# A change to a kernel

A Trainium2 kernel in raw Bass. Each change is traced through the code before it is run; then its result is given, and at the end why.

## The inputs

From the reference program:

~~~python
D_MODEL = 2048
BATCH = 1
SEQ = 256
DEPTH = 1
MLA_HEADS = 8
MLA_Q_RANK = 512
MLA_KV_RANK = 256
MLA_NOPE_DIM = 128
MLA_ROPE_DIM = 64
MLA_V_DIM = 128
MLA_QK_DIM = MLA_NOPE_DIM + MLA_ROPE_DIM
MLA_Q_BLOCK = 128
MOBA_HEADS = 8
MOBA_HEAD_DIM = 128
MOBA_BLOCK = 256
MOBA_TOPK = 3
MOBA_Q_CHUNK = 32
MLA_WIDTH = MLA_HEADS * MLA_V_DIM
MOBA_WIDTH = MOBA_HEADS * MOBA_HEAD_DIM
MIX_WIDTH = MLA_WIDTH + MOBA_WIDTH
IN_SPLITS = (MLA_Q_RANK, MLA_KV_RANK, MLA_ROPE_DIM, MOBA_WIDTH, MOBA_WIDTH, MOBA_WIDTH)
IN_PROJ_DIM = sum(IN_SPLITS)
FFN_DIM = 5632
ROPE_THETA = 10000.0
NORM_EPS = 1e-6
NEG_INF = -1e30
kernel_name = "hymba_mla_moba_macaron_block"
_drawn_inputs = setup_inputs
def setup_inputs(seed: int = 0) -> dict:
    key = jax.random.key(seed)
    ks = jax.random.split(key, 24)
    def w(k, fan_in, fan_out):
        return jax.random.normal(k, (DEPTH, fan_in, fan_out), jnp.float32) * fan_in ** -0.5
    def g(k, n):
        return 1.0 + 0.02 * jax.random.normal(k, (DEPTH, n), jnp.float32)
    return {
        "x": jax.random.normal(ks[0], (BATCH, SEQ, D_MODEL), jnp.float32),
        "ffn1_pre_g": g(ks[1], D_MODEL),
        "ffn1_w_gate": w(ks[2], D_MODEL, FFN_DIM),
        "ffn1_w_up": w(ks[3], D_MODEL, FFN_DIM),
        "ffn1_w_down": w(ks[4], FFN_DIM, D_MODEL),
        "ffn1_post_g": g(ks[5], D_MODEL),
        "mix_pre_g": g(ks[6], D_MODEL),
        "w_in": w(ks[7], D_MODEL, IN_PROJ_DIM),
        "mla_q_norm_g": g(ks[8], MLA_Q_RANK),
        "mla_kv_norm_g": g(ks[9], MLA_KV_RANK),
        "mla_w_uq": w(ks[10], MLA_Q_RANK, MLA_HEADS * MLA_QK_DIM),
        "mla_w_ukv": w(ks[11], MLA_KV_RANK, MLA_HEADS * (MLA_NOPE_DIM + MLA_V_DIM)),
        "mla_out_g": g(ks[12], MLA_WIDTH),
        "moba_out_g": g(ks[13], MOBA_WIDTH),
        "w_out": w(ks[14], MIX_WIDTH, D_MODEL),
        "mix_post_g": g(ks[15], D_MODEL),
        "ffn2_pre_g": g(ks[16], D_MODEL),
        "ffn2_w_gate": w(ks[17], D_MODEL, FFN_DIM),
        "ffn2_w_up": w(ks[18], D_MODEL, FFN_DIM),
        "ffn2_w_down": w(ks[19], FFN_DIM, D_MODEL),
        "ffn2_post_g": g(ks[20], D_MODEL),
    }
def setup_inputs(seed=0):
    import zlib
    import numpy as np
    out = dict(_drawn_inputs(seed))
    spreads = {}
    factors = {'ffn1_pre_g': 3.056,
     'ffn1_post_g': 4.423,
     'mla_q_norm_g': 6.387,
     'mla_kv_norm_g': 4.056,
     'mla_out_g': 22.667,
     'moba_out_g': 21.73,
     'mix_post_g': 10.629,
     'ffn2_pre_g': 19.875,
     'ffn2_post_g': 35.069}
    for name, (base, spread) in spreads.items():
        noise = np.random.default_rng([zlib.crc32(name.encode()), seed]).standard_normal(out[name].shape)
        drawn = base * np.exp(spread * noise) if base else spread * noise
        out[name] = __import__('jax').numpy.asarray(drawn.astype(out[name].dtype))
    for name, factor in factors.items():
        out[name] = (out[name] * factor).astype(out[name].dtype)
    return out
~~~

## The kernel

This version passes the check below. Parts that the changes do not touch are left out, as marked.

~~~python
from collections import namedtuple
from contextlib import ExitStack
import numpy as np
import concourse.bass as bass
from concourse import mybir
P = 128
TILES = 2
TOKENS = P * TILES
D = 2048
DC = D // P
FFN = 5632
FB = 256
N_FB = FFN // FB
FC = FFN // P
HEADS = 8
HD = 128
ROPE = 64
Q_RANK, KV_RANK = 512, 256
QC, KVC = Q_RANK // P, KV_RANK // P
BANK = 512
RAW = 4
PIECE = 2048
EPS = 1e-6
MASKED = -1e30
MOBA_SCALE = float(HD) ** -0.5
MLA_SCALE = float(HD + ROPE) ** -0.5
IN_BLOCKS, UQ_BLOCKS, UKV_BLOCKS, OUT_BLOCKS = 8, 4, 4, 4
LAT = KV_RANK + ROPE
UQ_WIDTH = 2 * (HD + ROPE)
GU1 = 0
DOWN1 = GU1 + 4 * N_FB
# ... lines 32 to 38 stand in the diff
HALF = FC // 2
B_GU1 = 0
B_IN = B_GU1 + N_FB
B_UQ = B_IN + IN_BLOCKS
B_UKV = B_UQ + UQ_BLOCKS
B_OUT = B_UKV + UKV_BLOCKS
# ... lines 45 to 48 left out
T_QK = T_CQ + 1
T_UQ = T_QK + 4
T_UKV = T_UQ + UQ_BLOCKS
T_GU2 = T_UKV + UKV_BLOCKS
K_GU1 = T_GU1
K_QK, K_UQ, K_UKV, K_GU2 = T_QK - 1, T_UQ - 1, T_UKV - 1, T_GU2 - 1
G_Q, G_KV = 4 * DC, 4 * DC + QC
G_ROWS = 4 * DC + QC + KVC
MOBA_TAB, MLA_TAB = 3 * HD // 2, 3 * ROPE // 2
(R_PRE1, R_POST1, R_PRE_MIX, R_KV, R_Q, R_MOBA, R_MLA, R_POST_MIX, R_PRE2, R_POST2) = range(10)
# ... lines 59 to 64 left out
def piece(first, i=0, step=0):
    return Piece(first + step * i, first % RAW, first // RAW + (step // RAW) * i, first % 2)
def build_layer(nc, x, xT_in, stream, gains, post_gains, rope, out):
    ctx = ExitStack()
    with ctx:
        def sb(name, shape, dt=F32, stack=ctx):
            return stack.enter_context(nc.sbuf_tensor(name, shape, dt))
        def sem(name):
            return ctx.enter_context(nc.semaphore(name))
        rows = sb("rows", [P, TILES, D])
        raw = sb("raw", [P, RAW, PIECE])
        w_hi = sb("w_hi", [P, 2, PIECE], F32R)
        w_lo = sb("w_lo", [P, 2, PIECE], F32R)
        gain_row = sb("gain_row", [P, D])
        ident = sb("ident", [P, P])
        mask = sb("mask", [P, 2 * P])
        gain_in = sb("gain_in", [G_ROWS, P])
        gain = sb("gain", [P, G_ROWS])
        tab = sb("tab", [P, TILES, MOBA_TAB + MLA_TAB])
        probs = sb("probs", [P, 2, 3 * P])
        sumsq = sb("sumsq", [P, TILES, 4])
        var = sb("var", [P, 10, TILES])
        rs = sb("rs", [P, 10, TILES])
        minus_half = sb("minus_half", [P, TILES])
        peak = sb("peak", [P, 2, TILES])
        shift = sb("shift", [P, 2, TILES])
        total = sb("total", [P, 2, TILES])
        rtotal = sb("rtotal", [P, 2, TILES])
        with ExitStack() as s:
            act_hi = sb("act_hi", [P, DC, TOKENS], F32R, s)
            act_lo = sb("act_lo", [P, DC, TOKENS], F32R, s)
        q2T = sb("q2T", [P, HEADS, TOKENS])
        k2T = sb("k2T", [P, HEADS, TOKENS])
        q2pT = sb("q2pT", [ROPE, HEADS, TOKENS])
# ... lines 99 to 104 stand in the diff
        k2pT = sb("k2pT", [ROPE, TOKENS])
        tab_r = sb("tab_r", [P, TILES, MOBA_TAB])
# ... lines 107 to 118 left out
            xT = sb("xT", [P, DC, TOKENS], F32, s)
# ... lines 120 to 123 left out
        masked = sb("masked", [P, 2, 3 * P])
        probsT = sb("probsT", [P, 2, 3 * P])
        sb("lat_pad", [P, 128])
        turn_in = sb("turn_in", [P, TILES, BANK])
        rot_a = sb("rot_a", [P, BANK])
# ... lines 129 to 131 left out
        banks = ctx.enter_context(nc.psum_tensor("banks", [P, 8, BANK], F32))
# ... lines 133 to 137 left out
        raw_landed = [sem(f"raw_landed{s}") for s in range(RAW)]
# ... lines 139 to 143 left out
        hi_ready = sem("hi_ready")
        lo_ready = sem("lo_ready")
        hid_hi_ready = sem("hid_hi_ready")
        piece_used = sem("piece_used")
        tile0_done = sem("tile0_done")
        rows_ready = sem("rows_ready")
        quad_turned = sem("quad_turned")
        act_hi_ready = sem("act_hi_ready")
        act_ready = sem("act_ready")
        squared = sem("squared")
        var_ready = sem("var_ready")
        rs_ready = sem("rs_ready")
        silu_ready = sem("silu_ready")
        taken = sem("taken")
        turned = sem("turned")
        kept = sem("kept")
        tab_scaled = sem("tab_scaled")
        rot_step = sem("rot_step")
# ... lines 162 to 168 stand in the diff
        shifted = sem("shifted")
        probs_ready = sem("probs_ready")
        probs_turned = sem("probs_turned")
        probs_kept = sem("probs_kept")
        head_ready = sem("head_ready")
        totalled = sem("totalled")
        head_out = sem("head_out")
        x_dram = x.rearrange("b (t p) d -> p (b t) d", p=P)
        out_dram = out.rearrange("b (t p) d -> p (b t) d", p=P)
        def cut(t, slot, chunks, width):
            return t[:, slot, 0:chunks * width].rearrange("p (c n) -> p c n", c=chunks)
        def result(block, t):
            return banks[:, 2 * (block % 2) + t, :]
        def tile_of(t):
            return slice(t * P, (t + 1) * P)
        def quarter(k):
# ... lines 185 to 196 stand in the diff
            def raw_free(pc):
                if not (isinstance(pc.index, int) and pc.index < RAW):
                    sp.wait_ge(lo_ready, pc.index - RAW + 1)
            def load(pc, width=PIECE):
                raw_free(pc)
                sp.dma_start(raw[:, pc.slot, 0:width], stream[:, bass.ds(pc.index, 1), 0:width]
                             .rearrange("p o n -> p (o n)")).then_inc(raw_landed[pc.slot], 16)
            def load_from(first, end):
                with sp.Fori(0, (end - first) // RAW) as i:
                    for n in range(RAW):
                        load(piece(first + n, i, RAW))
# ... lines 208 to 216 stand in the diff
                load(piece(IN + n), 4 * LAT)
            load_from(IN + 4, IN + 12)
            load_gain_row(1, 4)
# ... lines 220 to 227 stand in the diff
            for k in range(4):
                for t in range(TILES):
                    sp.wait_ge(rows_ready, 24 + 2 * k + t + 1)
                    sp.dma_start(out_dram[:, t, quarter(k)], rows[:, t, quarter(k)]).then_inc(stored, 16)
            sp.wait_ge(stored, 16 * 4 * TILES)
# ... lines 233 to 269 left out
        def _(act):
            def take_high(pc, width=PIECE):
                act.wait_ge(raw_landed[pc.slot], 16 * (pc.fills + 1))
                if not (isinstance(pc.index, int) and pc.index < 2):
                    act.wait_ge(piece_used, pc.index - 1)
                nc.scalar.activation(w_hi[:, pc.split, 0:width], raw[:, pc.slot, 0:width], ACT.Copy)\
                  .then_inc(hi_ready, 1)
            def turn_high(turn, k):
                if turn == 0:
                    act.wait_ge(xT_landed[k], 16)
                else:
# ... lines 281 to 287 stand in the diff
                if squares[0]:
                    act.wait_ge(squared, squares[0])
                nc.scalar.activation(scratch, of, ACT.Square, accum_out=sumsq[:, tile, col:col + 1])\
                  .then_inc(squared, 1)
                squares[0] += 1
# ... lines 293 to 295 left out
            def silu_block(stage, b):
                first = B_GU1 if stage == GU1 else B_GU2
                if not (isinstance(b, int) and b == 0):
                    act.wait_ge(taken, 2 * first + 2 * b)
                job = R_PRE1 if stage == GU1 else R_PRE2
                return first, job
            def gate(stage, b, parity):
                first, job = silu_block(stage, b)
                for t in range(TILES):
                    nc.scalar.activation(silu[:, t, :], result(parity, t)[:, 0:FB], ACT.Silu,
                                         scale=rs[:, job, t:t + 1]).then_inc(silu_ready, 1)
            def keep_hidden(stage, b):
                first = T_GU1 if stage == GU1 else T_GU2
                act.wait_ge(turned, first + b + 1)
# ... lines 310 to 323 stand in the diff
                take_high(piece(stage + 3))
                act.wait_ge(rs_ready, (R_PRE1 if stage == GU1 else R_PRE2) + 1)
# ... lines 326 to 394 left out
            def mix_in():
# ... lines 396 to 409 left out
                nc.scalar.copy(k2pT[:, :], banks[0:ROPE, 7, 0:TOKENS]).then_inc(kept, 1)
# ... lines 411 to 417 left out
                with act.Fori(0, 2) as n:
                    for e in range(2):
                        for i in range(4):
                            take_high(piece(IN + 12 + 4 * e + i, n, 8))
# ... lines 422 to 471 stand in the diff
                        act.wait_ge(tile0_done, FC + n + 1)
                    else:
# ... lines 474 to 485 stand in the diff
                    square_out(n - 1)
                    take_high(piece(OUT + 4 * n + 2))
                    take_high(piece(OUT + 4 * n + 3))
                take_high(piece(GU2))
                square_out(OUT_BLOCKS - 1)
                take_high(piece(GU2 + 1))
# ... lines 492 to 497 stand in the diff
            gate_up(GU1, 0)
            down(GU1, DOWN1)
# ... lines 500 to 510 left out
        def _(dve):
            def take_low(pc, width=PIECE):
                dve.wait_ge(hi_ready, pc.index + 1)
                nc.vector.tensor_tensor(w_lo[:, pc.split, 0:width], raw[:, pc.slot, 0:width],
                                        w_hi[:, pc.split, 0:width], ALU.subtract).then_inc(lo_ready, 1)
            def turn_low(turn, k):
                for j in range(4):
                    c = 4 * k + j
# ... lines 519 to 526 stand in the diff
                    dve.wait_ge(turned, turns + b)
                for t in range(TILES):
                    dve.wait_ge(silu_ready, b * 2 + (2 * turns_before(stage) + t + 1))
                    nc.vector.scalar_tensor_tensor(
                        out=hid[:, t, :], in0=result(parity, t)[:, FB:], scalar=rs[:, job, t:t + 1],
                        in1=silu[:, t, :], op0=ALU.mult, op1=ALU.mult).then_inc(taken, 1)
            def turns_before(stage):
                return 0 if stage == GU1 else N_FB
            def add_residual(job, turn, second_piece=None):
                for k in range(4):
                    for t in range(TILES):
                        if k == 0 and t == 0:
                            dve.wait_ge(rs_ready, job + 1)
                            dve.wait_ge(y_scaled, scaled_parts[job])
                        nc.vector.scalar_tensor_tensor(
                            out=rows[:, t, quarter(k)], in0=scaled[:, t, quarter(k)], scalar=rs[:, job, t:t + 1],
                            in1=rows[:, t, quarter(k)], op0=ALU.mult, op1=ALU.add).then_inc(rows_ready, 1)
                    if turn is not None and k >= 1:
                        turn_low(turn, k - 1)
                    if turn is not None and k == 1:
                        take_low(*second_piece)
                if turn is not None:
# ... lines 549 to 556 stand in the diff
                multiply_hidden(stage, 0, 0)
                take_low(piece(stage + 6))
# ... lines 559 to 565 left out
            def take_low_down(pc, n, hid_base):
                dve.wait_ge(hi_ready, pc.index + 1)
# ... lines 568 to 685 left out
            def split_q2(j):
                dve.wait_ge(piece_used, UQ + j + 1)
                dve.wait_ge(turned, T_UQ + j)
                for t in range(TILES):
                    if t == 1:
                        dve.wait_ge(taken, 2 * (B_UQ + j) + 1)
# ... lines 692 to 695 left out
                    a, b, to = rotate(to, of[:, :, HD:].rearrange("p h (a d) -> p h a d", a=2),
                                      tab_q[:, t, :], 2, ROPE // 2)
# ... lines 698 to 707 stand in the diff
                                            of[:, :, 0:HD], rs[:, R_KV, t:t + 1], None, ALU.mult)
                    nc.vector.tensor_scalar(v2[:, t, 2 * j * HD:(2 * j + 2) * HD].rearrange("p (h n) -> p h n", h=2),
                                            of[:, :, HD:], rs[:, R_KV, t:t + 1], None, ALU.mult).then_inc(taken, 1)
            def latent_up():
                uq_width = QC * 2 * (HD + ROPE)
                dve.wait_ge(rs_ready, R_Q + 1)
                for t in range(TILES):
                    nc.vector.tensor_scalar(tab_q[:, t, :], tab[:, t, MOBA_TAB:], rs[:, R_Q, t:t + 1],
                                            None, ALU.mult).then_inc(tab_scaled, 1)
# ... lines 717 to 720 left out
                split_q2(0)
                take_low(piece(UQ + 2), uq_width)
# ... lines 723 to 780 stand in the diff
                    take_low(piece(OUT + 4 * n + 1))
                    scale_out(n - 1)
# ... lines 783 to 786 left out
            def scale_out(n):
                for t in range(TILES):
# ... lines 789 to 801 stand in the diff
            scale_down(1, 4)
            add_residual(R_POST1, 1, (piece(IN + 1), 4 * LAT))
            mix_in()
            latent_up()
# ... lines 806 to 811 stand in the diff
            add_residual(R_POST2, None)
        @block.tensor
        def _(pe):
            def three_passes(out_ap, hi, lo, rhs_hi, rhs_lo, start, stop, chain=False):
                nc.tensor.matmul(out_ap, hi, rhs_hi, start=start, stop=False, skip_group_check=chain)
                nc.tensor.matmul(out_ap, hi, rhs_lo, start=False, stop=False, skip_group_check=chain)
# ... lines 818 to 839 stand in the diff
                        mm = three_passes(result(parity, t)[:, 0:width], act_hi[:, c, tile_of(t)],
                                          act_lo[:, c, tile_of(t)], rhs_hi[:, j, :], rhs_lo[:, j, :],
                                          start=(c == 0), stop=(c == DC - 1))
                mm.then_inc(piece_used, 1)
# ... lines 844 to 951 left out
            def latent_block(pc, blk, first, chunks, rhs, width):
                pe.wait_ge(lo_ready, pc.index + 1)
                pe.wait_ge(taken, 2 * blk - 2)
                rhs_hi, rhs_lo = rhs
                for c in range(chunks):
                    for t in range(TILES):
                        mm = three_passes(result(blk, t)[:, 0:width], lat_hi[:, first + c, tile_of(t)],
                                          lat_lo[:, first + c, tile_of(t)], rhs_hi[:, c, :], rhs_lo[:, c, :],
                                          start=(c == 0), stop=(c == chunks - 1))
                return mm
# ... lines 962 to 971 left out
            def turn_k2(j):
                pe.wait_ge(taken, 2 * (B_UKV + j) + 2)
                pe.wait_ge(kept, K_UKV + j)
                for t in range(TILES):
                    for h in range(2):
                        mm = nc.tensor.transpose(banks[:, 4 + t, tile_of(h)], turn_in[:, t, tile_of(h)], ident[:, :])
                mm.then_inc(turned, 1)
            def latent_up():
                width = 2 * (HD + ROPE)
                for j in range(UQ_BLOCKS):
                    pc = piece(UQ + j)
                    rhs = [cut(w, pc.split, QC, width) for w in (w_hi, w_lo)]
                    latent_block(pc, B_UQ + j, 0, QC, rhs, width).then_inc(piece_used, 1)
# ... lines 985 to 1001 stand in the diff
                for t, at in ((0, slice(0, P)), (1, slice(P, 3 * P))):
                    keys = slice(0, (t + 1) * P)
                    if u < HEADS:
                        mm = nc.tensor.matmul(s[:, at], qkT[:, h, tile_of(t)], qkT[:, HEADS + h, keys],
                                              start=True, stop=True)
                    else:
                        nc.tensor.matmul(s[:, at], q2T[:, h, tile_of(t)], k2T[:, h, keys], start=True, stop=False)
                        mm = nc.tensor.matmul(s[:, at], q2pT[:, h, tile_of(t)], k2pT[:, keys], start=False, stop=True)
                mm.then_inc(scores_ready, 1)
            def turn_probs(u):
                a = u % 2
                pe.wait_ge(probs_ready, u + 1)
                if u >= 2:
                    pe.wait_ge(probs_kept, u - 1)
                for n in range(3):
                    mm = nc.tensor.transpose(banks[:, 2 + a, tile_of(n)], probs[:, a, tile_of(n)], ident[:, :])
                mm.then_inc(probs_turned, 1)
            def weigh_values(u):
                a, h = u % 2, u % HEADS
                values = v1 if u < HEADS else v2
                cols = slice(h * HD, (h + 1) * HD)
                pe.wait_ge(probs_kept, u + 1)
                if u >= 2:
                    pe.wait_ge(head_out, u - 1)
                nc.tensor.matmul(banks[:, 4 + a, 0:P], probsT[:, a, 0:P], values[:, 0, cols], start=True, stop=True)
                nc.tensor.matmul(banks[:, 4 + a, P:2 * P], probsT[:, a, P:2 * P], values[:, 0, cols],
                                 start=True, stop=False)
# ... lines 1029 to 1049 stand in the diff
                        if n_turn is not None:
                            pe.wait_ge(act_ready, DC * n_turn + 4 * i + j + 1)
                        for t in range(TILES):
                            mm = chunk(j, t)
                    mm.then_inc(piece_used, 1)
                else:
                    if n_turn is not None:
                        pe.wait_ge(act_ready, DC * (n_turn + 1))
                    for t in range(TILES):
                        for j in range(4):
# ... lines 1060 to 1071 stand in the diff
                        if i == 0 and n >= 2:
                            pe.wait_ge(squared, 16 + 2 * (n - 1))
# ... lines 1074 to 1094 left out
    return np.concatenate(parts, axis=1).astype(np.float32)
def lay_out_weights(w):
    stream = np.zeros((P, PIECES, PIECE), np.float32)
    def put(first, a):
        groups, cols, chunks, _, width = a.shape
        a = a.transpose(3, 1, 0, 2, 4).reshape(P, cols * groups, chunks * width)
        stream[:, first:first + cols * groups, 0:chunks * width] = a
    def cut_up(m, chunks, width):
        rows, cols = m.shape
        return m.reshape(rows // (chunks * P), chunks, P, cols // width, width).transpose(0, 3, 1, 2, 4)
    for n, gu, dn in ((1, GU1, DOWN1), (2, GU2, DOWN2)):
        gate, up = (cut_up(w[f"ffn{n}_w_{k}"][0], 4, FB) for k in ("gate", "up"))
        put(gu, np.concatenate([gate, up], axis=4))
        put(dn, cut_up(w[f"ffn{n}_w_down"][0], 2, D // 2))
    w_in = w["w_in"][0]
    rest = Q_RANK + LAT
    put(IN, cut_up(w_in[:, Q_RANK:rest], 4, LAT))
# ... lines 1112 to 1126 stand in the diff
        "x_turned": np.ascontiguousarray(x[0].reshape(TOKENS, DC, P).transpose(2, 1, 0)),
        "weights": lay_out_weights(w),
# ... lines 1129 to 1136 left out
    ins = {f"in_{n}": a for n, a in arrays.items()}
    return run_bass_kernel_spmd(nc, [ins], core_ids=[0]).results[0]["out_rows"]
~~~

## The check

Each version is built for the chip and then run in the instruction-level simulator with its race detector on. The run must end, and the outputs must be finite and agree with the reference within bounds. A version can fail by a data race, a semaphore race, a deadlock, NaN or inf, wrong values, a read of memory that it has not written, or a refusal by the build. The simulator fills memory that was never written with NaN and refuses most reads of bytes that still belong to an earlier tile.

## Change 1, to the kernel above

~~~diff
--- before.py
+++ after.py
@@ -32,7 +32,7 @@
 IN = DOWN1 + FC
 UQ = IN + 4 * IN_BLOCKS
 UKV = UQ + UQ_BLOCKS
-OUT = UKV + UKV_BLOCKS // 2
+OUT = UKV + UKV_BLOCKS
 GU2 = OUT + 4 * OUT_BLOCKS
 DOWN2 = GU2 + 4 * N_FB
 PIECES = DOWN2 + FC
@@ -99,6 +99,9 @@
         v2 = sb("v2", [P, TILES, HEADS * HD])
         with ExitStack() as s:
             hidT = sb("hidT", [P, FC, TOKENS], F32, s)
+        with ExitStack() as s:
+            mix_hi = sb("mix_hi", [P, DC // 2, TOKENS], F32R, s)
+            mix_lo = sb("mix_lo", [P, DC // 2, TOKENS], F32R, s)
         qkT = sb("qkT", [P, 2 * HEADS, TOKENS])
         v1 = sb("v1", [P, TILES, HEADS * HD])
         heads = sb("heads", [P, TILES, D])
@@ -162,7 +165,9 @@
         pe_rows = sem("pe_rows")
         lat_hi_ready = sem("lat_hi_ready")
         lat_ready = sem("lat_ready")
-        kv_half = sem("kv_half")
+        first_landed = sem("first_landed")
+        first_hi_ready = sem("first_hi_ready")
+        first_lo_ready = sem("first_lo_ready")
         y_scaled = sem("y_scaled")
         scores_ready = sem("scores_ready")
         peaked = sem("peaked")
@@ -185,12 +190,15 @@
             return slice(k * BANK, (k + 1) * BANK)
         def down_banks(half, t):
             return ((6, 0), (2, 4))[half][t]
-        def turn_bank(k, j):
-            return (6, 4)[k % 2] + j // 2
-        def turn_at(k, j):
-            return banks[:, turn_bank(k, j), (j % 2) * TOKENS:(j % 2 + 1) * TOKENS]
+        def turn_at(turn, k, j):
+            bank = ((0, 0, 4, 6) if turn == 2 else (6, 4, 6, 4))[k] + j // 2
+            return banks[:, bank, (j % 2) * TOKENS:(j % 2 + 1) * TOKENS]
+        def act_split(turn, c):
+            if turn == 2 and c < DC // 2:
+                return mix_hi[:, c, :], mix_lo[:, c, :]
+            return act_hi[:, c, :], act_lo[:, c, :]
         def turned_chunk(turn, c):
-            return xT[:, c, :] if turn == 0 else turn_at(c // 4, c % 4)
+            return xT[:, c, :] if turn == 0 else turn_at(turn, c // 4, c % 4)
         block = ctx.enter_context(nc.Block())
         @block.sync
         def _(sp):
@@ -208,9 +216,13 @@
             def load_gain_row(n, uses):
                 sp.wait_ge(y_scaled, uses)
                 sp.dma_start(gain_row[:, :], post_gains[n, :].partition_broadcast(P)).then_inc(gain_row_landed, 16)
+            sp.dma_start(raw[:, 0, 0:PIECE // 2], stream[:, 0, 0:PIECE // 2]).then_inc(first_landed, 16)
             for n in range(RAW):
-                load(piece(n))
+                if n:
+                    load(piece(n))
                 sp.dma_start(xT[:, 4 * n:4 * n + 4, :], xT_in[:, 4 * n:4 * n + 4, :]).then_inc(xT_landed[n], 16)
+                if n == 0:
+                    sp.dma_start(raw[:, 0, PIECE // 2:], stream[:, 0, PIECE // 2:]).then_inc(raw_landed[0], 16)
             sp.dma_start(rows[:, :, :], x_dram).then_inc(rows_landed, 16)
             load_from(RAW, IN)
             for n in range(4):
@@ -220,8 +232,8 @@
             load_from(IN + 12, UQ)
             for n in range(UQ_BLOCKS):
                 load(piece(UQ + n), QC * UQ_WIDTH)
-            load(piece(UKV))
-            load(piece(UKV + 1))
+            for n in range(UKV_BLOCKS):
+                load(piece(UKV + n), KVC * BANK)
             load_from(OUT, GU2 + 4)
             load_gain_row(2, 4 + 2 * OUT_BLOCKS)
             load_from(GU2 + 4, PIECES)
@@ -281,7 +293,7 @@
                     act.wait_ge(quad_turned, 4 * (turn - 1) + k + 1)
                 for j in range(4):
                     c = 4 * k + j
-                    nc.scalar.activation(act_hi[:, c, :], turned_chunk(turn, c), ACT.Copy,
+                    nc.scalar.activation(act_split(turn, c)[0], turned_chunk(turn, c), ACT.Copy,
                                          scale=gain[:, DC * turn + c:DC * turn + c + 1]).then_inc(act_hi_ready, 1)
             squares = [0]
             def square(of, scratch, tile, col):
@@ -310,14 +322,19 @@
                 nc.scalar.copy(hidT[:, bass.ds(2 * b, 2), :],
                                banks[:, 4, :].rearrange("p (c n) -> p c n", c=2)).then_inc(kept, 1)
             def gate_up(stage, turn):
-                if turn == 0:
-                    take_high(piece(stage))
                 turn_high(turn, 0)
                 if turn == 0:
+                    act.wait_ge(raw_landed[0], 16)
+                    nc.scalar.activation(w_hi[:, 0, PIECE // 2:], raw[:, 0, PIECE // 2:], ACT.Copy)\
+                      .then_inc(hi_ready, 1)
                     take_high(piece(stage + 1))
                 turn_high(turn, 1)
-                take_high(piece(stage + 2))
-                turn_high(turn, 2)
+                if turn == 0:
+                    turn_high(turn, 2)
+                    take_high(piece(stage + 2))
+                else:
+                    take_high(piece(stage + 2))
+                    turn_high(turn, 2)
                 turn_high(turn, 3)
                 act.wait_ge(rows_landed, 16)
                 square_rows()
@@ -422,50 +439,69 @@
                         keep_qk(2 * n + e)
                 for i in range(4):
                     take_high(piece(IN + 28 + i))
+            def take_high_half(pc, half):
+                cols = slice(half * PIECE // 2, (half + 1) * PIECE // 2)
+                if half == 0:
+                    act.wait_ge(raw_landed[pc.slot], 16 * (pc.fills + 1))
+                    act.wait_ge(piece_used, pc.index - 1)
+                ins = nc.scalar.activation(w_hi[:, pc.split, cols], raw[:, pc.slot, cols], ACT.Copy)
+                if half == 1:
+                    ins.then_inc(hi_ready, 1)
             def latent_up():
                 uq_width = QC * 2 * (HD + ROPE)
-                take_high(piece(UQ), uq_width)
-                take_high(piece(UQ + 1), uq_width)
-                take_high(piece(UQ + 2), uq_width)
+                for j in range(UQ_BLOCKS):
+                    take_high(piece(UQ + j), uq_width)
                 keep_q2(0)
-                take_high(piece(UQ + 3), uq_width)
+                take_high(piece(UKV), KVC * BANK)
                 keep_q2(1)
-                take_high(piece(UKV))
+                take_high(piece(UKV + 1), KVC * BANK)
                 keep_q2(2)
-                take_high(piece(UKV + 1))
+                take_high(piece(UKV + 2), KVC * BANK)
                 keep_q2(3)
+                take_high(piece(UKV + 3), KVC * BANK)
                 keep_k2(0)
                 take_high(piece(OUT))
                 keep_k2(1)
+                exponentials(0)
                 keep_k2(2)
-                take_high(piece(OUT + 1))
+                exponentials(1)
                 keep_k2(3)
+                keep_probs(0)
+            def exponentials(u):
+                a = u % 2
+                scale = MOBA_SCALE if u < HEADS else MLA_SCALE
+                act.wait_ge(shifted, u + 1)
+                if u >= 2:
+                    act.wait_ge(probs_turned, u - 1)
+                    act.wait_ge(totalled, u - 1)
+                nc.scalar.activation(probs[:, a, 0:P], masked[:, a, 0:P], ACT.Exp, bias=shift[:, a, 0:1],
+                                     scale=scale, accum_out=total[:, a, 0:1])
+                nc.scalar.activation(probs[:, a, P:], masked[:, a, P:], ACT.Exp, bias=shift[:, a, 1:2],
+                                     scale=scale, accum_out=total[:, a, 1:2]).then_inc(probs_ready, 1)
+            def keep_probs(u):
+                a = u % 2
+                act.wait_ge(probs_turned, u + 1)
+                if u >= 2:
+                    act.wait_ge(head_ready, u - 1)
+                nc.scalar.copy(probsT[:, a, :], banks[:, 2 + a, 0:3 * P]).then_inc(probs_kept, 1)
+            def square_heads(half, t):
+                act.wait_ge(head_out, (half + 1) * HEADS)
+                square(heads[:, t, half * D // 2:(half + 1) * D // 2], rot_a[:, :].bitcast(BF16), t, half)
             def attention():
-                for u in range(2 * HEADS + 1):
+                for u in range(2, 2 * HEADS + 1):
                     if u < 2 * HEADS:
-                        a = u % 2
-                        scale = MOBA_SCALE if u < HEADS else MLA_SCALE
-                        act.wait_ge(shifted, u + 1)
-                        if u >= 2:
-                            act.wait_ge(probs_turned, u - 1)
-                            act.wait_ge(totalled, u - 1)
-                        nc.scalar.activation(probs[:, a, 0:P], masked[:, a, 0:P], ACT.Exp, bias=shift[:, a, 0:1],
-                                             scale=scale, accum_out=total[:, a, 0:1])
-                        nc.scalar.activation(probs[:, a, P:], masked[:, a, P:], ACT.Exp, bias=shift[:, a, 1:2],
-                                             scale=scale, accum_out=total[:, a, 1:2]).then_inc(probs_ready, 1)
-                    if u >= 1:
-                        a = (u - 1) % 2
-                        act.wait_ge(probs_turned, u)
-                        if u >= 3:
-                            act.wait_ge(head_ready, u - 2)
-                        nc.scalar.copy(probsT[:, a, :], banks[:, 2 + a, 0:3 * P]).then_inc(probs_kept, 1)
-                    if u == HEADS + 3:
-                        square_heads(1, HEADS)
-                square_heads(0, 2 * HEADS)
-            def square_heads(half, done):
-                act.wait_ge(head_out, done)
-                for t in range(TILES):
-                    square(heads[:, t, half * D // 2:(half + 1) * D // 2], rot_a[:, :].bitcast(BF16), t, 1 - half)
+                        exponentials(u)
+                    keep_probs(u - 1)
+                    if u in (3, 4):
+                        take_high_half(piece(OUT + 1), u - 3)
+                    if u in (HEADS + 1, HEADS + 2):
+                        square_heads(0, u - HEADS - 1)
+                    if u == HEADS + 5:
+                        turn_high(2, 0)
+                    if u == HEADS + 7:
+                        turn_high(2, 1)
+                for t in range(TILES):
+                    square_heads(1, t)
             def square_out(n):
                 for t in range(TILES):
                     if t == 0:
@@ -474,12 +510,10 @@
                         act.wait_ge(piece_used, OUT + 4 * n + 4)
                     square(result(n, t), junk[:, 0:BANK], t, n)
             def mix_out():
-                turn_high(2, 0)
-                turn_high(2, 1)
                 take_high(piece(OUT + 2))
                 turn_high(2, 2)
+                take_high(piece(OUT + 3))
                 turn_high(2, 3)
-                take_high(piece(OUT + 3))
                 for n in range(1, OUT_BLOCKS):
                     take_high(piece(OUT + 4 * n))
                     take_high(piece(OUT + 4 * n + 1))
@@ -492,6 +526,9 @@
             act.dma_start(gain_in[:, :], gains).then_inc(gains_landed, 16)
             act.dma_start(tab[:, :, :], rope.rearrange("(t p) n -> p t n", p=P)).then_inc(tab_landed, 16)
             act.dma_start(gain_row[:, :], post_gains[0, :].partition_broadcast(P)).then_inc(gain_row_landed, 16)
+            act.wait_ge(first_landed, 16)
+            nc.scalar.activation(w_hi[:, 0, 0:PIECE // 2], raw[:, 0, 0:PIECE // 2], ACT.Copy)\
+              .then_inc(first_hi_ready, 1)
             act.wait_ge(gains_turned, 1)
             nc.scalar.copy(gain[:, :], banks[:, 7, 256:256 + G_ROWS]).then_inc(gains_kept, 1)
             act.wait_ge(gains_kept, 1)
@@ -519,8 +556,8 @@
                     if j % 2 == 0:
                         dve.wait_ge(act_hi_ready, DC * turn + c + 2)
                     nc.vector.scalar_tensor_tensor(
-                        out=act_lo[:, c, :], in0=turned_chunk(turn, c), scalar=gain[:, DC * turn + c:DC * turn + c + 1],
-                        in1=act_hi[:, c, :], op0=ALU.mult, op1=ALU.subtract).then_inc(act_ready, 1)
+                        out=act_split(turn, c)[1], in0=turned_chunk(turn, c),
+                        scalar=gain[:, DC * turn + c:DC * turn + c + 1], in1=act_split(turn, c)[0], op0=ALU.mult, op1=ALU.subtract).then_inc(act_ready, 1)
             def multiply_hidden(stage, b, parity):
                 blocks, turns, job = ((B_GU1, T_GU1, R_PRE1) if stage == GU1 else (B_GU2, T_GU2, R_PRE2))
                 if not (isinstance(b, int) and b == 0):
@@ -549,8 +586,6 @@
                     turn_low(turn, 3)
             scaled_parts = {R_POST1: 4, R_POST_MIX: 4 + 2 * OUT_BLOCKS, R_POST2: 8 + 2 * OUT_BLOCKS}
             def gate_up(stage):
-                for i in range(2, 4):
-                    take_low(piece(stage + i))
                 dve.wait_ge(rs_ready, (R_PRE1 if stage == GU1 else R_PRE2) + 1)
                 take_low(piece(stage + 4))
                 take_low(piece(stage + 5))
@@ -698,10 +733,7 @@
                     rotate_done(a, b, to, 10 + 2 * j + t + 1).then_inc(taken, 1)
             def split_kv2(j):
                 dve.wait_ge(turned, T_UKV + j)
-                if j % 2 == 0:
-                    dve.wait_ge(kv_half, j // 2 + 1)
-                else:
-                    dve.wait_ge(piece_used, UKV + j // 2 + 1)
+                dve.wait_ge(piece_used, UKV + j + 1)
                 for t in range(TILES):
                     of = result(j, t).rearrange("p (h n) -> p h n", h=2)
                     nc.vector.tensor_scalar(turn_in[:, t, 0:2 * HD].rearrange("p (h n) -> p h n", h=2),
@@ -723,58 +755,83 @@
                 split_q2(1)
                 take_low(piece(UQ + 3), uq_width)
                 split_q2(2)
-                take_low(piece(UKV))
+                take_low(piece(UKV), KVC * BANK)
                 split_q2(3)
-                take_low(piece(UKV + 1))
+                take_low(piece(UKV + 1), KVC * BANK)
                 split_kv2(0)
+                take_low(piece(UKV + 2), KVC * BANK)
                 split_kv2(1)
+                take_low(piece(UKV + 3), KVC * BANK)
+                mask_scores(0)
+                split_kv2(2)
                 take_low(piece(OUT))
-                split_kv2(2)
+                mask_scores(1)
                 split_kv2(3)
-                take_low(piece(OUT + 1))
+            def mask_scores(u):
+                a = u % 2
+                scale = MOBA_SCALE if u < HEADS else MLA_SCALE
+                s = banks[:, 6 + a, :]
+                dve.wait_ge(scores_ready, u + 1)
+                if u >= 2:
+                    dve.wait_ge(probs_ready, u - 1)
+                nc.vector.tensor_tensor_reduce(
+                    out=masked[:, a, 0:P], in0=s[:, 0:P], in1=mask[:, P:], scale=1.0, scalar=3 * MASKED,
+                    op0=ALU.add, op1=ALU.max, accum_out=peak[:, a, 0:1])
+                nc.vector.tensor_tensor_reduce(
+                    out=masked[:, a, P:], in0=s[:, P:3 * P], in1=mask[:, :], scale=1.0, scalar=3 * MASKED,
+                    op0=ALU.add, op1=ALU.max, accum_out=peak[:, a, 1:2]).then_inc(peaked, 1)
+                dve.wait_ge(peaked, u + 1)
+                nc.vector.tensor_scalar(shift[:, a, :], peak[:, a, :], -scale, None, ALU.mult)\
+                  .then_inc(shifted, 1)
+            def divide_head(u):
+                a = u % 2
+                at = u * HD
+                dve.wait_ge(probs_ready, u + 1)
+                nc.vector.reciprocal(rtotal[:, a, :], total[:, a, :]).then_inc(totalled, 1)
+                dve.wait_ge(totalled, u + 1)
+                dve.wait_ge(head_ready, u + 1)
+                for t in range(TILES):
+                    ins = nc.vector.tensor_scalar(heads[:, t, at:at + HD], banks[:, 4 + a, tile_of(t)],
+                                                  rtotal[:, a, t:t + 1], None, ALU.mult)
+                ins.then_inc(head_out, 1)
+            def take_low_half(pc, half):
+                cols = slice(half * PIECE // 2, (half + 1) * PIECE // 2)
+                dve.wait_ge(hi_ready, pc.index + 1)
+                ins = nc.vector.tensor_tensor(w_lo[:, pc.split, cols], raw[:, pc.slot, cols],
+                                              w_hi[:, pc.split, cols], ALU.subtract)
+                if half == 1:
+                    ins.then_inc(lo_ready, 1)
+            def scale_heads(k):
+                for t in range(TILES):
+                    nc.vector.tensor_scalar(heads[:, t, quarter(k)], heads[:, t, quarter(k)],
+                                            rs[:, R_MOBA if k < 2 else R_MLA, t:t + 1], None, ALU.mult)\
+                      .then_inc(rows_ready, 1)
             def attention():
-                for u in range(2 * HEADS + 2):
+                for u in range(2, 2 * HEADS + 2):
                     if u < 2 * HEADS:
-                        a = u % 2
-                        scale = MOBA_SCALE if u < HEADS else MLA_SCALE
-                        s = banks[:, a, :]
-                        dve.wait_ge(scores_ready, u + 1)
-                        if u >= 2:
-                            dve.wait_ge(probs_ready, u - 1)
-                        nc.vector.tensor_tensor_reduce(
-                            out=masked[:, a, 0:P], in0=s[:, 0:P], in1=mask[:, P:], scale=1.0, scalar=3 * MASKED,
-                            op0=ALU.add, op1=ALU.max, accum_out=peak[:, a, 0:1])
-                        nc.vector.tensor_tensor_reduce(
-                            out=masked[:, a, P:], in0=s[:, P:3 * P], in1=mask[:, :], scale=1.0, scalar=3 * MASKED,
-                            op0=ALU.add, op1=ALU.max, accum_out=peak[:, a, 1:2]).then_inc(peaked, 1)
-                        dve.wait_ge(peaked, u + 1)
-                        nc.vector.tensor_scalar(shift[:, a, :], peak[:, a, :], -scale, None, ALU.mult)\
-                          .then_inc(shifted, 1)
-                    if u >= 2:
-                        v = u - 2
-                        a = v % 2
-                        at = (D // 2 if v < HEADS else 0) + (v % HEADS) * HD
-                        dve.wait_ge(probs_ready, v + 1)
-                        nc.vector.reciprocal(rtotal[:, a, :], total[:, a, :]).then_inc(totalled, 1)
-                        dve.wait_ge(totalled, v + 1)
-                        dve.wait_ge(head_ready, v + 1)
-                        for t in range(TILES):
-                            ins = nc.vector.tensor_scalar(heads[:, t, at:at + HD], banks[:, 4 + a, tile_of(t)],
-                                                          rtotal[:, a, t:t + 1], None, ALU.mult)
-                        ins.then_inc(head_out, 1)
+                        mask_scores(u)
+                    if u == 2 * HEADS:
+                        turn_low(2, 1)
+                    divide_head(u - 2)
+                    if u in (5, 6):
+                        take_low_half(piece(OUT + 1), u - 5)
+                    if u == HEADS + 3:
+                        dve.wait_ge(rs_ready, R_MOBA + 1)
+                        dve.wait_ge(head_out, HEADS)
+                        scale_heads(0)
+                    if u == HEADS + 4:
+                        scale_heads(1)
+                    if u == HEADS + 6:
+                        turn_low(2, 0)
             def mix_out():
                 dve.wait_ge(rs_ready, R_MLA + 1)
                 dve.wait_ge(head_out, 2 * HEADS)
-                for k in range(4):
-                    for t in range(TILES):
-                        job = R_MLA if k < 2 else R_MOBA
-                        nc.vector.tensor_scalar(heads[:, t, quarter(k)], heads[:, t, quarter(k)],
-                                                rs[:, job, t:t + 1], None, ALU.mult).then_inc(rows_ready, 1)
-                    if k >= 1:
-                        turn_low(2, k - 1)
+                scale_heads(2)
+                scale_heads(3)
+                take_low(piece(OUT + 2))
+                turn_low(2, 2)
+                take_low(piece(OUT + 3))
                 turn_low(2, 3)
-                take_low(piece(OUT + 2))
-                take_low(piece(OUT + 3))
                 dve.wait_ge(gain_row_landed, 32)
                 for n in range(1, OUT_BLOCKS):
                     take_low(piece(OUT + 4 * n))
@@ -789,13 +846,20 @@
                     dve.wait_ge(squared, 16 + 2 * n + t + 1)
                     nc.vector.tensor_tensor(scaled[:, t, quarter(n)], result(n, t), gain_row[:, quarter(n)],
                                             ALU.mult).then_inc(y_scaled, 1)
+            dve.wait_ge(first_hi_ready, 1)
+            nc.vector.tensor_tensor(w_lo[:, 0, 0:PIECE // 2], raw[:, 0, 0:PIECE // 2], w_hi[:, 0, 0:PIECE // 2],
+                                    ALU.subtract).then_inc(first_lo_ready, 1)
             dve.wait_ge(gains_kept, 1)
-            take_low(piece(GU1))
             turn_low(0, 0)
+            dve.wait_ge(hi_ready, 1)
+            nc.vector.tensor_tensor(w_lo[:, 0, PIECE // 2:], raw[:, 0, PIECE // 2:], w_hi[:, 0, PIECE // 2:],
+                                    ALU.subtract).then_inc(lo_ready, 1)
             take_low(piece(GU1 + 1))
             turn_low(0, 1)
             turn_low(0, 2)
+            take_low(piece(GU1 + 2))
             turn_low(0, 3)
+            take_low(piece(GU1 + 3))
             gate_up(GU1)
             down(GU1, DOWN1, 2, 1)
             take_low(piece(IN), 4 * LAT)
@@ -806,6 +870,8 @@
             attention()
             mix_out()
             add_residual(R_POST_MIX, 3, (piece(GU2 + 1),))
+            take_low(piece(GU2 + 2))
+            take_low(piece(GU2 + 3))
             gate_up(GU2)
             down(GU2, DOWN2, 26, 3)
             scale_down(1, 28)
@@ -818,22 +884,30 @@
                 return nc.tensor.matmul(out_ap, lo, rhs_hi, start=False, stop=stop, skip_group_check=chain)
             def turn(n_turn, k):
                 source = heads if n_turn == 2 else rows
-                if k >= 2:
+                if n_turn != 2 and k >= 2:
                     pe.wait_ge(act_ready, DC * n_turn + 4 * (k - 1))
+                if n_turn == 2 and k == 1:
+                    pe.wait_ge(act_ready, DC * n_turn + 4)
                 for t in range(TILES):
                     pe.wait_ge(rows_ready, 8 * (n_turn - 1) + 2 * k + t + 1)
                     for j in range(4):
                         c = 4 * k + j
-                        mm = nc.tensor.transpose(turn_at(k, j)[:, tile_of(t)],
+                        mm = nc.tensor.transpose(turn_at(n_turn, k, j)[:, tile_of(t)],
                                                  source[:, t, c * P:(c + 1) * P], ident[:, :])
                 mm.then_inc(quad_turned, 1)
             def dense_piece(pc, i, blk, parity, width=BANK, n_turn=None):
-                pe.wait_ge(lo_ready, pc.index + 1)
+                halves = isinstance(pc.index, int) and pc.index == 0
+                if halves:
+                    pe.wait_ge(first_lo_ready, 1)
+                else:
+                    pe.wait_ge(lo_ready, pc.index + 1)
                 if i == 0 and not (isinstance(blk, int) and blk in (B_GU1, B_GU1 + 1)):
                     pe.wait_ge(taken, blk * 2 - 2)
                 rhs_hi, rhs_lo = cut(w_hi, pc.split, 4, width), cut(w_lo, pc.split, 4, width)
                 for j in range(4):
                     c = 4 * i + j
+                    if halves and j == 2:
+                        pe.wait_ge(lo_ready, 1)
                     if n_turn is not None:
                         pe.wait_ge(act_ready, DC * n_turn + c + 1)
                     for t in range(TILES):
@@ -985,17 +1059,20 @@
                     if j >= 1:
                         turn_q2(j - 1)
                 for j in range(UKV_BLOCKS):
-                    pc = piece(UKV + j // 2)
-                    rhs = [cut(w, pc.split, KVC, 2 * BANK)[:, :, quarter(j % 2)] for w in (w_hi, w_lo)]
-                    mm = latent_block(pc, B_UKV + j, QC, KVC, rhs, BANK)
-                    mm.then_inc(piece_used if j % 2 else kv_half, 1)
+                    pc = piece(UKV + j)
+                    rhs = [cut(w, pc.split, KVC, BANK) for w in (w_hi, w_lo)]
+                    latent_block(pc, B_UKV + j, QC, KVC, rhs, BANK).then_inc(piece_used, 1)
+                    if j >= 2:
+                        scores(j - 2)
                     if j == 0:
                         turn_q2(UQ_BLOCKS - 1)
                     else:
                         turn_k2(j - 1)
+                scores(2)
                 turn_k2(UKV_BLOCKS - 1)
+                turn_probs(0)
             def scores(u):
-                s = banks[:, u % 2, :]
+                s = banks[:, 6 + u % 2, :]
                 if u >= 2:
                     pe.wait_ge(peaked, u - 1)
                 h = u % HEADS
@@ -1029,21 +1106,25 @@
                 nc.tensor.matmul(banks[:, 4 + a, P:2 * P], probsT[:, a, 2 * P:], values[:, 1, cols],
                                  start=False, stop=True).then_inc(head_ready, 1)
             def attention():
-                pe.wait_ge(kept, K_GU2)
-                pe.wait_ge(taken, 2 * B_OUT)
-                for u in range(2 * HEADS + 2):
-                    if u < 2 * HEADS:
+                for u in range(2, 2 * HEADS + 2):
+                    if u == HEADS:
+                        pe.wait_ge(kept, K_GU2)
+                    if 2 < u < 2 * HEADS:
                         scores(u)
-                    if 1 <= u <= 2 * HEADS:
+                    if u <= 2 * HEADS:
                         turn_probs(u - 1)
-                    if u >= 2:
-                        weigh_values(u - 2)
+                    weigh_values(u - 2)
+                    if u == HEADS + 4:
+                        turn(2, 0)
+                    if u == HEADS + 7:
+                        turn(2, 1)
             def out_piece(pc, i, n, n_turn=None):
                 pe.wait_ge(lo_ready, pc.index + 1)
                 rhs_hi, rhs_lo = cut(w_hi, pc.split, 4, BANK), cut(w_lo, pc.split, 4, BANK)
                 def chunk(j, t):
                     c = 4 * i + j
-                    return three_passes(result(n, t), act_hi[:, c, tile_of(t)], act_lo[:, c, tile_of(t)],
+                    hi, lo = act_split(2, c)
+                    return three_passes(result(n, t), hi[:, tile_of(t)], lo[:, tile_of(t)],
                                         rhs_hi[:, j, :], rhs_lo[:, j, :], start=(c == 0), stop=(c == DC - 1))
                 if i < 3:
                     for j in range(4):
@@ -1060,12 +1141,12 @@
                             mm = chunk(j, t)
                         mm.then_inc(piece_used if t else tile0_done, 1)
             def mix_out():
-                turn(2, 0)
-                turn(2, 1)
-                out_piece(piece(OUT), 0, 0, 2)
+                pe.wait_ge(act_ready, 2 * DC + DC // 2)
+                out_piece(piece(OUT), 0, 0)
                 turn(2, 2)
+                out_piece(piece(OUT + 1), 1, 0)
                 turn(2, 3)
-                for i in range(1, 4):
+                for i in range(2, 4):
                     out_piece(piece(OUT + i), i, 0, 2)
                 for n in range(1, OUT_BLOCKS):
                     for i in range(4):
@@ -1112,15 +1193,16 @@
     put(IN + 4, cut_up(w_in[:, 0:Q_RANK], 4, BANK))
     put(IN + 8, cut_up(w_in[:, rest:], 4, BANK))
     put(UQ, cut_up(w["mla_w_uq"][0], QC, UQ_WIDTH))
-    put(UKV, cut_up(w["mla_w_ukv"][0], KVC, 2 * BANK))
-    put(OUT, cut_up(w["w_out"][0], 4, BANK))
+    put(UKV, cut_up(w["mla_w_ukv"][0], KVC, BANK))
+    w_out = w["w_out"][0]
+    put(OUT, cut_up(np.concatenate([w_out[D // 2:], w_out[:D // 2]]), 4, BANK))
     return stream
 def kernel(**inputs):
     import concourse.bacc as bacc
     from concourse.bass_utils import run_bass_kernel_spmd
     w = {name: np.asarray(a) for name, a in inputs.items()}
     x = np.ascontiguousarray(w["x"])
-    gains = [w[n][0] for n in ("ffn1_pre_g", "mix_pre_g", "mla_out_g", "moba_out_g", "ffn2_pre_g",
+    gains = [w[n][0] for n in ("ffn1_pre_g", "mix_pre_g", "moba_out_g", "mla_out_g", "ffn2_pre_g",
                                "mla_q_norm_g", "mla_kv_norm_g")]
     arrays = {
         "x": x,
~~~

### Trace

Step 1, the hunks in order.
- `OUT = UKV + UKV_BLOCKS`: IN=132, UQ=164, UKV=168, OUT goes from 170 to 172, GU2=188.
- `mix_hi`, `mix_lo` are allocated in a closed stack just before `qkT`.
- `kv_half` goes; `first_landed`, `first_hi_ready`, `first_lo_ready` come.
- `turn_at` takes the turn (turn 2: banks 0, 0, 4, 6 for k=0..3); `act_split` sends turn 2, c<8 to the mix buffers.
- SP: piece 0 in two halves; four UKV loads of 1024 columns.
- ACT: reordered GU1 start; split high copy of OUT+1; scores of heads 0 and 1 begin in `latent_up`; MoBA squares and turns 0, 1 move inside attention.
- DVE: the matching moves; heads stored at `u * HD`, MoBA first.
- PE: half waits for piece 0; scores in banks 6, 7; turns inside attention; new `mix_out`.
- Host: UKV cut by BANK, `w_out` halves swapped, the two output gains swapped.

Step 2, piece 0. SP fills columns 0:1024 under `first_landed`, and 1024:2048 under `raw_landed[0]`, 16. ACT waits for each before its copy; DVE waits `first_hi_ready` 1, then `hi_ready` 1. PE waits `first_lo_ready` before c=0, 1 (512 columns each) and `lo_ready` 1 at j=2. Can piece 4 overwrite slot 0 early? SP waits `lo_ready >= 1`, which comes from the second DVE subtraction. VectorE is a strict FIFO queue, and the first subtraction precedes it. Slot 0 then climbs to 32, as `fills + 1` expects.

Step 3, does the reordered start lock? ACT: turn 0, second half, piece 1, turns 1 and 2, then `take_high(2)` waiting `piece_used` 1. PE needs only `act_ready` 4 and `lo_ready` 1 for piece 0, and DVE gives both before `take_low(1)`. DVE's `take_low(GU1 + 2)` follows `turn_low(0, 2)`, which ACT has served beforehand. Piece 3 needs `piece_used` 2, hence c=4..7, already turned. GU2+2 and GU2+3 are moved out of `gate_up` to its caller, so each is still split once. No cycle.

Step 4, numbering. The stream is contiguous: UKV 168..171 has slots 0..3 and fills 42. `load_from(OUT, GU2 + 4)` covers 20 pieces, five trips; the rest is 128, 32 trips. Each UKV block now increments `piece_used`, so `split_kv2(j)` waiting UKV+j+1 matches. `w_ukv` is 256 x 2048: cut gives four pieces of 2 x 512 = 1024 columns, equal to the load and to `cut(w, pc.split, KVC, BANK)`.

Step 5, `latent_up`. ACT takes all four UQ pieces first; UQ+3 needs UQ+1 used, and PE's `latent_block(1)` precedes `turn_q2(0)`, so `keep_q2(0)` is not needed. UKV needs UQ+2 used, after `turn_q2(0)`. UKV+1 needs UQ+3 used, after `turn_q2(1)`, which needs `keep_q2(0)`, done. UKV+2 needs UKV used, then UKV+3 needs UKV+1 used, before `turn_k2(0)`.
PE at j=2: `taken >= 70` from `split_kv2(0)`, then `scores(0)`, then `turn_k2(1)`. At j=3: lo of UKV+3 is produced before `mask_scores(0)`; `scores(1)`, then `turn_k2(2)` on `taken` 74 from `split_kv2(2)`, which follows `mask_scores(0)`. `scores(2)` waits `peaked` 1. ACT's `exponentials(1)` needs `mask_scores(1)`, which needs `take_low(OUT)`; ACT has copied OUT before (`piece_used` 171). `turn_k2(3)` needs `taken` 76 and `keep_k2(2)`. `turn_probs(0)` needs `probs_ready` 1. All are met.

Step 6, banks in that overlap. Could `turn_k2(0)` in banks 4 and 5 meet a copy of turned q2 still in progress? It waited `kept >= K_UKV`, all q2 copies. `turn_probs(0)` writes bank 2, where block UKV+3 lay: `turn_k2(3)` waited `taken` 76. `weigh_values(0)` writes bank 4, read by `keep_k2(3)`. The old `kept` wait was moved to u=8; what remains is `probs_kept >= 1`, incremented by `keep_probs(0)`, behind `keep_k2(3)` on ACT's strict FIFO. That holds the bank.

Step 7, early use of `masked` and `probsT`. Both sit over memory used earlier; masked + probsT + lat_pad is 3072+3072+512 = 6656 bytes, the size of two tiles of 832 latent columns. The lines that name the occupant are left out. `mask_scores(0)` waits `scores_ready` 1, behind all of PE's UQ and first UKV work, which read `lat_hi` made from the latents; `rs_ready >= R_Q + 1` was waited too. Nothing printed reads the unturned latents afterwards. `turn_in` and `rot_a` are separate allocations.

Step 8, attention ranges. PE u=2..17: scores 3..15, `turn_probs` 1..15, weigh 0..15. ACT u=2..16: exponentials 2..15, keep 1..15. DVE: mask 2..15, divide 0..15. With the prologue, each index occurs once. At u=2, ACT's `exponentials(2)` needs `totalled` 1 from `divide_head(0)`, which needs `weigh_values(0)` and `probs_kept` 1, already issued. MLA scores from u=8 have `kept >= K_GU2`; v2 is covered by `taken` 76.

Step 9, the turns. ACT squares MoBA at u=9 and 10 on `head_out` 8, reached in DVE's u=9. DVE at u=11 scales quarter 0 (`rows_ready` 9, 10), at 12 quarter 1 (11, 12). PE u=12 waits 9, 10 and fills banks 0, 1. ACT u=13 waits `quad_turned` 5; DVE u=14 makes `act_ready` 36; PE u=15 waits 36 before refilling 0, 1. ACT u=15 waits 6 after `keep_probs(14)`, whose turn PE issues before `turn(2, 1)`. DVE u=16 turns low before `divide_head(14)`; ACT does not need that division for u=15, since `exponentials(15)` wants `totalled` 14, from `divide_head(13)`. No cycle. ACT and DVE in one bank are kept apart by `act_hi_ready` at c+2.

Step 10, does `mix_hi` damage live bytes? 8*256*4 = 8192 bytes each, 16384 together, exactly `qkT` (16*256*4). The last `qkT` read is `scores(7)`; the first mix write waits on `quad_turned` 5, a PE transpose issued later, and matmuls complete in order. `heads` and `v1` lie beyond. The peak does not grow, as hidT's 45056 bytes cover it.

Step 11, OUT. The halves of OUT+1 wait `piece_used` 172, freeing split 1; only half 1 increments `hi_ready` and `lo_ready`. `mix_out`: `act_ready` 40 frees banks 0, 1 for `result(0, t)`. `turn(2, 2)` uses 4, 5 after `rows_ready` 13, behind `divide_head(15)`; `turn(2, 3)` uses 6, 7 after the last mask. ACT's OUT+3 needs OUT+1 used, which PE does before `turn(2, 3)`; DVE follows the same order. Pieces 2 and 3 still wait on `act_ready` for c>=8.

Step 12, values. Heads columns 0:1024 are MoBA; gains, `R_MOBA if k < 2` and the swapped `w_out` agree. `sumsq` column 0 is still MoBA, first in time, so the unseen rs code meets the same order. Gain is an SBUF pointer scalar, and F32R outputs go to F32R buffers, as before.

Step 13, forecast. No fault was found. The riskiest new access is the mix buffers over `qkT`, closed by the `quad_turned` wait in `turn_high`; the next is bank 4 at `weigh_values(0)`, closed by `pe.wait_ge(probs_kept, u + 1)` with ACT's FIFO. Left-out allocation and rs lines remain the doubt. The version should pass.

Verdict before the run: it passes the check (chance of passing: 88 in 100).

### Result

The version passed the check.

## Why change 1 passed

A near version failed with a data race:

~~~text
PsumBankConflict: PSUM bank conflict (core 0): DVE READ(banks) and the earlier PE WRITE(banks) both use PSUM bank 2, partitions 0-31, and nothing orders them: the earlier instruction is PE instruction #4306 and engine DVE is only synchronized with PE instructions through #4303.
Prior Instruction I-4599 :  PE Matmult out=[dt.float32@banks_set+1280:[[4096, 128], [1, 128]]] in=[dt.float32@ident_set:[[128, 128], [1, 128]], dt.float32@probs_set+256:[[768, 128], [1, 128]]] start_tensor_calc=True stop_tensor_calc=True is_transpose=True tile_size=(128, 128) tile_position=(0, 0)  update:S[probs_turned]++1
[cut]
~~~

From that version to this one:

~~~diff
--- before.py
+++ after.py
@@ -466,6 +466,6 @@
                 keep_k2(2)
                 exponentials(1)
+                keep_k2(3)
                 keep_probs(0)
-                keep_k2(3)
             def exponentials(u):
                 a = u % 2
@@ -1069,7 +1069,7 @@
                     else:
                         turn_k2(j - 1)
-                turn_probs(0)
                 scores(2)
                 turn_k2(UKV_BLOCKS - 1)
+                turn_probs(0)
             def scores(u):
                 s = banks[:, 6 + u % 2, :]
~~~

The easiest place to break is PSUM bank 2 where attention starts inside `latent_up`. The last latent block (j=3) lies in banks 2 and 3, which DVE reads in `split_kv2(3)`, and `turn_probs(0)` writes bank 2. Its own wait, `pe.wait_ge(probs_ready, u + 1)`, needs only `exponentials(0)`, which follows `mask_scores(0)`. DVE issues that before `split_kv2(3)`, so it proves nothing about that read.

In the passing version `turn_k2(UKV_BLOCKS - 1)` stands first. Its `pe.wait_ge(taken, 2 * (B_UKV + j) + 2)` is 2 * 37 + 2 = 76, the last increment of `split_kv2(3)`.

The near version issued `turn_probs(0)` before that wait. The message names the PE transpose from `probs_set+256` into `banks_set+1280`, which is bank 2 (1280 = 1024 + 256), against a DVE read of bank 2 that is synchronized only through PE #4303. The DVE instruction is not printed; `split_kv2(3)` is the likely one.

The rule is in the message, and the PSUM page of the Trainium skill agrees: two engines on one bank and quadrant must be ordered. The page reports an error status and wrong data on trn2 when they collide.

The other moved line, `keep_k2(3)` before `keep_probs(0)`, makes `probs_kept` 1 cover ACT's read of bank 4 before `weigh_values(0)` writes it. The old order alone was not run.

The trace in hindsight. The forecast was right. Step 6 decided it: it named bank 2 with `taken` 76, and bank 4 with `keep_probs(0)` behind `keep_k2(3)`, the two orders that the near version lacked. Step 13 ranked the mix buffers over `qkT` as riskier than bank 4 and left bank 2 out of its ranking.

Step 1 is false in "MoBA squares and turns 0, 1 move inside attention": the MoBA squares already stood there, as `if u == HEADS + 3:` with `square_heads(1, HEADS)`; only the turns moved in.

Step 8 is false in tying `totalled` 1 to `weigh_values(0)` and `probs_kept` 1: in `divide_head(0)` the reciprocal increments `totalled` before `dve.wait_ge(head_ready, u + 1)`, so `exponentials(2)` needs only the reciprocal, which waits on `probs_ready` 1. The conclusion that nothing locks there still holds.

Step 7 rested on left-out lines for what lies under `masked` and `probsT`. Step 6 named banks 4 and 5 for the q2 copies without printed lines, and step 12 leaned on unseen rs code. The pass settles these doubts for the simulator only.

To carry over. When a pipeline's first stages are pulled into the phase before, check for each PSUM bank they write that the writer has already waited for the old phase's last reader, since the stage's own data wait may come from work issued before that read.
